# A change to a kernel

A Trainium2 kernel in Tile. Each change is traced through the code before it is run; then its result is given, and at the end why.

## The inputs

From the reference program:

~~~python
D_MODEL = 1024
BATCH = 1
SEQ = 4096
DEPTH = 1
CHUNK = 64
Q_BLOCK = 128
FOX_HEADS = 8
FOX_HEAD_DIM = 64
FOX_WIDTH = FOX_HEADS * FOX_HEAD_DIM
RET_HEADS = 4
RET_HEAD_DIM = 128
RET_WIDTH = RET_HEADS * RET_HEAD_DIM
D_MIX = FOX_WIDTH + RET_WIDTH
SPLIT_SIZES = [FOX_WIDTH, FOX_WIDTH, FOX_WIDTH, FOX_WIDTH, FOX_HEADS, RET_WIDTH, RET_WIDTH, RET_WIDTH, RET_WIDTH]
D_IN = sum(SPLIT_SIZES)
ROPE_BASE = 10000.0
NORM_EPS = 1e-6
GN_EPS = 1e-5
kernel_name = "hybrid_fox_retention_block"
_drawn_inputs = setup_inputs
def setup_inputs(seed: int = 0) -> dict:
    key = jax.random.key(seed)
    kx, kg1, kin, kfb, kout, kg2 = jax.random.split(key, 6)
    x = jax.random.normal(kx, (BATCH, SEQ, D_MODEL), jnp.float32)
    pre_norm_gain = 1.0 + 0.02 * jax.random.normal(kg1, (DEPTH, D_MODEL), jnp.float32)
    w_in = jax.random.normal(kin, (DEPTH, D_MODEL, D_IN), jnp.float32) * (D_MODEL ** -0.5)
    fox_forget_bias = jnp.linspace(1.0, 6.0, FOX_HEADS, dtype=jnp.float32)[None, :] + 0.01 * jax.random.normal(kfb, (DEPTH, FOX_HEADS), jnp.float32)
    w_out = jax.random.normal(kout, (DEPTH, D_MIX, D_MODEL), jnp.float32) * (D_MIX ** -0.5)
    post_norm_gain = 1.0 + 0.02 * jax.random.normal(kg2, (DEPTH, D_MODEL), jnp.float32)
    return {"x": x, "pre_norm_gain": pre_norm_gain, "w_in": w_in, "fox_forget_bias": fox_forget_bias, "w_out": w_out, "post_norm_gain": post_norm_gain}
def setup_inputs(seed=0):
    import zlib
    import numpy as np
    out = dict(_drawn_inputs(seed))
    spreads = {}
    factors = {}
    for name, (base, spread) in spreads.items():
        noise = np.random.default_rng([zlib.crc32(name.encode()), seed]).standard_normal(out[name].shape)
        drawn = base * np.exp(spread * noise) if base else spread * noise
        out[name] = __import__('jax').numpy.asarray(drawn.astype(out[name].dtype))
    for name, factor in factors.items():
        out[name] = (out[name] * factor).astype(out[name].dtype)
    return out
~~~

## The kernel

This version passes the check below. Parts that the changes do not touch are left out, as marked.

~~~python
import math
from contextlib import ExitStack
import concourse.bass as bass
import concourse.tile as tile
from concourse import mybir
from concourse._compat import with_exitstack
F32 = mybir.dt.float32
F32R = mybir.dt.float32r
F16 = mybir.dt.float16
BF16 = mybir.dt.bfloat16
AF = mybir.ActivationFunctionType
ALU = mybir.AluOpType
AX = mybir.AxisListType
D = 1024
KT = 8
FH = 8
RH = 4
NEG = -1.0e30
NORM_EPS = 1e-6
GN_EPS = 1e-5
PSHIFT = 24.0
PASSES = ((0, 0), (0, 1), (1, 0))
COST_MM = 216.0
PLO_POOL = (1,)
# ... lines 25 to 38 left out
):
    nc = tc.nc
    S = x.shape[1]
    NT = S // 128
    NB = S // 512
    x2 = x[0]
    w2 = w_in[0]
    wo2 = w_out[0]
    out2 = out[0]
    KC = max(8, NB + 1)
    BUFS = dict(w=8, xt=8, kc=KC, vt=KC, s4=5, xq=4, lq=2, s2=9, z1=5, pf=2, ph=5, pl=5, sm=13, cc=2, st=2, mx=2, pv=2, gen=2)
    sbp = ctx.enter_context(tc.tile_pool(name="sbp", bufs=1))
    psp = ctx.enter_context(tc.tile_pool(name="psp", bufs=1, space=bass.MemoryType.PSUM))
    drp = ctx.enter_context(tc.tile_pool(name="drp", bufs=1, space=bass.MemoryType.DRAM))
    cnt = [0]
    def SB(tag, shape, dt=F32):
        cnt[0] += 1
        return sbp.tile(shape, dt, tag=tag, name=f"{tag}_{cnt[0]}", bufs=BUFS.get(tag, 1))
    def PS(tag):
        cnt[0] += 1
        return psp.tile([128, 512], F32, tag=tag, name=f"{tag}_{cnt[0]}", bufs=BUFS[tag])
    def DR(name, shape, dt=F32):
        return drp.tile(shape, dt, tag=name, name=name)
    def f32(ap):
        return ap.bitcast(F32)
    def mm(o, lhsT, rhs, start, stop):
        nc.tensor.matmul(out=o, lhsT=lhsT, rhs=rhs, start=start, stop=stop, skip_group_check=True)
    def dma(o, i):
        nc.sync.dma_start(out=o, in_=i)
    chains = []
    def spawn(gen):
        if next(gen, None) is not None:
            chains.append(gen)
    def tick():
        for c in list(chains):
            if next(c, None) is None:
                chains.remove(c)
    def flush():
        while chains:
            tick()
    def tt(o, a, b, op):
        nc.vector.tensor_tensor(out=o, in0=a, in1=b, op=op)
    def ts(o, a, s1, s2, op0, op1):
        nc.vector.tensor_scalar(out=o, in0=a, scalar1=s1, scalar2=s2, op0=op0, op1=op1)
    def stt(o, a, s, b, op0, op1):
        nc.vector.scalar_tensor_tensor(out=o, in0=a, scalar=s, in1=b, op0=op0, op1=op1)
    XT = DR("XT", [NB, KT, 128, 2, 512])
    QL = [DR(f"QL{h}", [2, 64, S]) for h in range(FH)]
    KL = [DR(f"KL{h}", [2, 64, S]) for h in range(FH)]
    CK = DR("CK", [3, FH, S])
    ZO = DR("ZO", [3, 512])
    VD = [DR(f"VD{g}", [4, 128, NT, 129], F16) for g in range(2)]
    ZD = [DR(f"ZD{g}", [4, 128, NT, 64]) for g in range(2)]
    MX = [DR(f"MX{b}", [KT, 128, 4, 128]) for b in range(NB)]
# ... lines 93 to 106 left out
    vsc = [SB(f"vsc{g}", [128, 2]) for g in range(2)]
    state = [SB(f"state{h}", [128, 5, 128]) for h in range(2)]
    def setup():
        dma(gain, pre_gain[0].rearrange("(k p) -> p k", p=128))
        dma(csb, cst[:, 0:NC1])
    def setup2():
        dma(fbb, fbias[0:1, :].to_broadcast([128, FH]))
        nc.vector.memset(nhalf, -0.5)
        nc.vector.memset(onesr, 1.0)
        mk = SB("s2", [128, 2, 128])
        dma(mk, cst[:, NC1 : NC1 + 256].rearrange("p (a i) -> p a i", a=2))
        zo = SB("s2", [3, 512])
        nc.vector.memset(zo, 1.0)
        nc.vector.memset(zo[0:1], 0.0)
        dma(ZO, zo)
        on = SB("s2", [FH, 512])
        nc.vector.memset(on, 1.0)
        for b in range(NB):
            dma(CK[0, :, b * 512 : (b + 1) * 512], on)
        nc.vector.tensor_copy(out=idb, in_=idf)
        nc.vector.tensor_copy(out=maskT, in_=mk[:, 0, :])
        nc.vector.tensor_copy(out=maskM, in_=mk[:, 1, :])
    def w_raw(g, k):
        rows = slice(k * 128, (k + 1) * 128)
        raw = SB("s4", [128, 1024 + (FH if g == 0 else 0)])
        if g == 4:
            dma(raw, wo2[rows, :])
            return raw
        base = 0 if g < 2 else 2048 + FH
        src = w2[rows, base : base + 2048].rearrange("p (s c) -> p s c", s=4)[:, :, (g % 2) * 256 : (g % 2) * 256 + 256]
        if g == 0:
            dma(raw[:, 0:768].rearrange("p (s c) -> p s c", s=3), src[:, 0:3])
            dma(raw[:, 768:776], w2[rows, 2048 : 2048 + FH])
            dma(raw[:, 776:1032], src[:, 3])
        else:
            dma(raw.rearrange("p (s c) -> p s c", s=4), src)
        return raw
    def w_split(g, k, raw):
        wt = SB("w", [128, 2, 1024 + FH], F32R)
        n = raw.shape[1]
        hi, lo = wt[:, 0, 0:n], wt[:, 1, 0:n]
        if g == 4:
            nc.scalar.copy(out=hi, in_=raw)
            tt(lo, raw, f32(hi), ALU.subtract)
        else:
            gk = gain[:, k : k + 1]
            nc.scalar.activation(out=hi, in_=raw, func=AF.Copy, scale=gk)
            stt(lo, raw, gk, f32(hi), ALU.mult, ALU.subtract)
        return wt
    def v_scale(g, W):
        mk = SB("sm", [128, KT])
        for k in range(KT):
            nc.vector.tensor_reduce(out=mk[:, k : k + 1], in_=f32(W[k][:, 0, 512:768]), axis=AX.X, op=ALU.max, apply_absolute_value=True)
            if k + 1 < KT:
                yield 1
        m1 = SB("sm", [128, 1])
        nc.vector.tensor_reduce(out=m1, in_=mk, axis=AX.X, op=ALU.max)
        yield 1
        p = PS("gen")
        nc.tensor.transpose(p[0:1, 0:128], m1, idf)
        m2 = SB("sm", [1, 1])
        nc.vector.tensor_reduce(out=m2, in_=p[0:1, 0:128], axis=AX.X, op=ALU.max)
        yield 1
        ts(m2, m2, 1e-30, 1.0 / 32.0, ALU.max, ALU.mult)
        yield 1
        p2 = PS("gen")
        mm(p2[:, 0:1], onesr, m2, True, True)
        yield 1
        nc.vector.tensor_copy(out=vsc[g][:, 1:2], in_=p2[:, 0:1])
        nc.vector.reciprocal(out=vsc[g][:, 0:1], in_=p2[:, 0:1])
        yield 1
        ts(vsc[g][:, 0:1], vsc[g][:, 0:1], 0.5, None, ALU.mult, ALU.bypass)
    def a_load(b, n0, n1, tag="s4"):
        xs = []
        for t in range(n0, n1):
            xt_ = SB(tag, [128, D])
            dma(xt_, x2[b * 512 + t * 128 : b * 512 + (t + 1) * 128, :])
            xs.append(xt_)
        return xs
    def ptt(o, a, b, op):
        nc.gpsimd.tensor_tensor(out=o, in0=a, in1=b, op=op)
    def rstd_of(ss, n, scale, eps):
        v, r, a = (SB("sm", [128, 4])[:, 0:n] for _ in range(3))
        nc.gpsimd.tensor_scalar(out=v, in0=ss[:, 0:n], scalar1=scale, scalar2=eps, op0=ALU.mult, op1=ALU.add)
        ptt(r, v, nhalf[:, 0:n], ALU.pow)
        ptt(a, r, r, ALU.mult)
        ptt(a, a, v, ALU.mult)
        nc.gpsimd.tensor_scalar(out=a, in0=a, scalar1=-0.5, scalar2=1.5, op0=ALU.mult, op1=ALU.add)
        ptt(r, r, a, ALU.mult)
        return r
    def a_norm(xs):
        n = len(xs)
        ss = SB("sm", [128, 4])
        for t in range(n):
            junk = SB("s2", [128, D], BF16)
            nc.scalar.activation(out=junk, in_=xs[t], func=AF.Square, accum_out=ss[:, t : t + 1])
            yield 1
        r = rstd_of(ss, n, 1.0 / D, NORM_EPS)
        yield 1
        yield 1
        for t in range(n):
            ts(xs[t], xs[t], r[:, t : t + 1], None, ALU.mult, ALU.bypass)
            yield 1
    def split_bank(p, o):
        nc.scalar.copy(out=o[:, 0, :], in_=p)
        tt(o[:, 1, :], p, f32(o[:, 0, :]), ALU.subtract)
    def a_k(b, xs, t0, k, X):
        if t0 == 0:
            X.append(SB("kc" if b % 2 == 0 else "xt", [128, 2, 512], F32R))
        o = X[k]
        n = len(xs)
        p = PS("gen")
        for t in range(n):
            nc.tensor.transpose(p[:, t * 128 : (t + 1) * 128], xs[t][:, k * 128 : (k + 1) * 128], idf)
        sl = slice(t0 * 128, (t0 + n) * 128)
        nc.scalar.copy(out=o[:, 0, sl], in_=p[:, 0 : n * 128])
        yield 1
        tt(o[:, 1, sl], p[:, 0 : n * 128], f32(o[:, 0, sl]), ALU.subtract)
        if t0 + n == 4:
            for _ in range(3):
                yield 1
            dma(XT[b, k], f32(o))
    def xt_load(b, k):
        o = SB("xt", [128, 2, 512], F32R)
        dma(f32(o), XT[b, k])
        return o
    def unit(outs, lhs, rhss):
        for k in range(KT):
            for i, (pw, px) in enumerate(PASSES):
                for o, r in zip(outs, rhss):
                    mm(o, lhs(k, pw, px), r(k, pw, px), k == 0 and i == 0, k == KT - 1 and i == 2)
            yield k
    def unit_T(W, X, col, p):
        return unit([p], lambda k, pw, px: W[k][:, pw, col : col + 128], [lambda k, pw, px: X[k][:, px, :]])
    def unit_N(W, X, t, cols, ps):
        return unit(
            ps,
            lambda k, pw, px: X[k][:, px, t * 128 : (t + 1) * 128],
            [lambda k, pw, px, c=c: W[k][:, pw, c[0] : c[1]] for c in cols],
        )
    def evac_qk(p, g, b, j):
# ... lines 248 to 254 left out
        yield 1
        tt(lo, p, f32(hi), ALU.subtract)
        for _ in range(3):
            yield 1
        dst = QL if j < 2 else KL
        sl = slice(b * 512, (b + 1) * 512)
        for a in range(2):
            h = 4 * g + 2 * (j % 2) + a
            ps = slice(a * 64, (a + 1) * 64)
            if g == 0:
                dma(dst[h][ih, :, sl], f32(hi[ps]))
                dma(dst[h][1 - ih, :, sl], f32(lo[ps]))
            else:
                dma(dst[h][:, :, sl].rearrange("w p t -> p w t"), f32(st[ps]))
    def fox_stage():
        vst = SB("s4", [128, 4, 4, 129], F16)
        nc.gpsimd.memset(vst[:, :, :, 64:65], 1.0)
        return vst, [None]
    def evac_vz(pv_, pz, g, b, t, vst, zst, pf_=None, ff=None):
        if t % 2 == 0:
            zst[0] = SB("s2", [128, 4, 2, 64])
        zs = zst[0]
        f = vsc[g][:, 0:1]
        pvh = pv_.rearrange("p (h d) -> p h d", h=4)
        nc.scalar.activation(out=vst[:, :, t, 0:64], in_=pvh, func=AF.Copy, scale=f)
        th = SB("z1", [128, 256])
        nc.scalar.activation(out=th, in_=pz, func=AF.Tanh, scale=0.5)
        if pf_ is not None:
            tt(ff[:, t, :], pf_, fbb, ALU.add)
        yield 1
        stt(vst[:, :, t, 65:129], pvh, f, vst[:, :, t, 0:64], ALU.mult, ALU.subtract)
        stt(zs[:, :, t % 2, :], th.rearrange("p (h d) -> p h d", h=4), 1.0, pz.rearrange("p (h d) -> p h d", h=4), ALU.add, ALU.mult)
        for _ in range(3):
            yield 1
        if t % 2:
            dma(ZD[g][:, :, 4 * b + t - 1 : 4 * b + t + 1, :].rearrange("h p t d -> p h (t d)"), zs.rearrange("p h t d -> p h (t d)"))
        if t == 3:
            dma(VD[g][:, :, 4 * b : 4 * b + 4, :].rearrange("h p t d -> p h (t d)"), vst.rearrange("p h t d -> p h (t d)"))
    def forget_block(b, ff):
        n = 4 * FH
        f = ff.rearrange("p t h -> p (t h)")
        a = SB("sm", [128, n])
        e = SB("sm", [128, n])
        y = SB("sm", [128, n])
        q = SB("sm", [128, n])
        y2 = SB("sm", [128, n])
        yield 1
        yield 1
        stt(a, f, -1.0, f, ALU.mult, ALU.min)
        yield 1
        nc.scalar.activation(out=e, in_=a, func=AF.Exp)
        yield 1
        ts(y, e, 2.0, None, ALU.add, ALU.bypass)
        yield 1
        nc.vector.reciprocal(out=y, in_=y)
        yield 1
        tt(y, y, e, ALU.mult)
        yield 1
        tt(y2, y, y, ALU.mult)
        yield 1
        ts(q, y2, 1.0 / 17.0, None, ALU.mult, ALU.bypass)
        for c in (15.0, 13.0, 11.0, 9.0, 7.0, 5.0, 3.0):
            yield 1
            stt(q, q, 1.0 / c, y2, ALU.add, ALU.mult)
        yield 1
        stt(q, q, 1.0, y, ALU.add, ALU.mult)
        ts(a, f, 0.0, None, ALU.min, ALU.bypass)
        yield 1
        lf = SB("sm", [128, 4, FH])
        stt(lf.rearrange("p t h -> p (t h)"), q, -2.0, a, ALU.mult, ALU.add)
        yield 1
        yield 1
        p = PS("gen")
        for t in range(4):
            mm(p[0:FH, t * 128 : (t + 1) * 128], lf[:, t, :], tri, t == 0, t == 3)
        yield 1
        c = SB("s2", [FH, 512])
        carry = carries[-1]
        for t in range(4):
            sl = slice(t * 128, (t + 1) * 128)
            if t == 0 and carry is None:
                nc.vector.tensor_copy(out=c[:, sl], in_=p[0:FH, sl])
            else:
                prev = carry[:, 511:512] if t == 0 else c[:, t * 128 - 1 : t * 128]
                ts(c[:, sl], p[0:FH, sl], prev, None, ALU.add, ALU.bypass)
            yield 1
        carries.append(c)
        hi, lo = SB("xq", [FH, 512], F32R), SB("lq", [FH, 512], F32R)
        nc.scalar.activation(out=hi, in_=c, func=AF.Copy, scale=-8.0)
        yield 1
        stt(lo, c, -8.0, f32(hi), ALU.mult, ALU.subtract)
        for _ in range(3):
            yield 1
        dma(CK[1, :, b * 512 : (b + 1) * 512], f32(hi))
        dma(CK[2, :, b * 512 : (b + 1) * 512], f32(lo))
    carries = [None]
    def phase_f0():
        setup()
        xs = a_load(0, 0, 4, "xt")
        raws = [w_raw(0, 0), w_raw(0, 1)]
        setup2()
        spawn(a_norm(xs))
        flush()
        W = []
        X = []
        banks = [PS("st"), PS("st"), PS("mx"), PS("mx")]
        units = []
        vs = v_scale(0, W)
        for k in range(KT):
            W.append(w_split(0, k, raws[k]))
            if k + 2 < KT:
                raws.append(w_raw(0, k + 2))
            spawn(a_k(0, xs, 0, k, X))
            tick()
            if k == 0:
                units = [unit_T(W, X, j * 128, banks[j]) for j in range(4)]
            for u in units:
                next(u)
            next(vs)
        chains.append(vs)
        for j in range(4):
            spawn(evac_qk(banks[j], 0, 0, j))
            tick()
        for b in range(NB):
            more = b + 1 < NB
            nX = []
            todo = []
            if more:
                xa = a_load(b + 1, 0, 2)
                xb = a_load(b + 1, 2, 4)
                todo = [(xa, 0, k) for k in range(KT)] + [(xb, 2, k) for k in range(KT)]
            ff = SB("sm", [128, 4, FH])
            ticks = [0 if b else 16]
            def f0_tick():
                ticks[0] += 1
                n = ticks[0]
                tick()
                if more:
                    if n == 9 or (b == 0 and n == 17):
                        spawn(a_norm(xa))
                    if n == 18:
                        spawn(a_norm(xb))
                    if n >= 28 and (n % 2 == 0 or b == 0) and todo:
                        xs, t0, k = todo.pop(0)
                        spawn(a_k(b + 1, xs, t0, k, nX))
            if b:
                for j in range(4):
                    p = PS("st")
                    for k in unit_T(W, X, j * 128, p):
                        f0_tick()
                    spawn(evac_qk(p, 0, b, j))
            vst, zst = fox_stage()
            if not more:
                flush()
                attn_prologue()
            for t in range(4):
                pa = PS("mx")
                pb = PS("pv")
                last = not more and t == 3
                for k in unit_N(W, X, t, ((512, 776), (776, 1032)), [pa[:, 0:264], pb[:, 0:256]]):
                    f0_tick()
                    if last:
                        f1.pre(k)
                spawn(evac_vz(pa[:, 0:256], pb[:, 0:256], 0, b, t, vst, zst, pa[:, 256:264], ff))
            assert not todo
            spawn(forget_block(b, ff))
            X = nX
        flush()
    class Group:
        def __init__(self, g):
            self.g = g
            self.W, self.X, self.raws = [], [], []
            self.done = 0
        def pre(self, k):
            self.raws.append(w_raw(self.g, k))
            if k >= 1:
                self.W.append(w_split(self.g, k - 1, self.raws[k - 1]))
            if self.g < 4:
                self.X.append(xt_load(0, k))
        def finish_pre(self):
            for k in (KT - 1,):
                self.W.append(w_split(self.g, k, self.raws[k]))
    f1, r0, r1, og = Group(1), Group(2), Group(3), Group(4)
    nxt_group = {1: r0, 2: r1, 3: og}
    def group_blocks(G):
        X = G.X
        for b in range(NB):
            nX = []
            def hook(k, b=b, nX=nX):
                if b + 1 < NB:
                    nX.append(xt_load(b + 1, k))
                else:
                    nxt_group[G.g].pre(k)
            yield b, X, hook
            G.done = b + 1
            X = nX
    def fill_f1():
        G = f1
        G.finish_pre()
        W = G.W
        yield 10000.0
        spawn(v_scale(1, W))
        for b, X, hook in group_blocks(G):
            for j in range(4):
                p = PS("gen")
                for k in unit_T(W, X, j * 128, p):
                    yield 3 * COST_MM
                spawn(evac_qk(p, 1, b, j))
            vst, zst = fox_stage()
            for t in range(4):
                p = PS("gen")
                for k in unit_N(W, X, t, ((512, 1024),), [p]):
                    if t == 3:
                        hook(k)
                    yield 3 * COST_MM
                spawn(evac_vz(p[:, 0:256], p[:, 256:512], 1, b, t, vst, zst))
    def rope_evac(p, rp, o):
        t2 = SB("s2", [128, 512])
        tt(o, p, rp[:, 0, :], ALU.mult)
        yield 1
        tt(t2[0:64], p[64:128], rp[0:64, 1, :], ALU.mult)
        yield 1
        tt(t2[64:128], p[0:64], rp[64:128, 1, :], ALU.mult)
        yield 1
        tt(o, o, t2, ALU.add)
    def group_norm(o, b, h, zz):
        o3 = o.rearrange("p (c i) -> p c i", c=4)
        mv = SB("sm", [128, 4, 2])
        bs = SB("sm", [128, 4, 6])
        yield 1
        for c in range(4):
            nc.vector.bn_stats(out=bs[:, c, :], in_=o3[:, c, :])
            if c % 2:
                yield 1
        for c in range(4):
            nc.vector.bn_aggr(out=mv[:, c, :], in_=bs[:, c, :])
        yield 1
        r = rstd_of(mv[:, :, 1], 4, 1.0, epsp[:, h : h + 1])
        for _ in range(3):
            yield 1
        for c in range(4):
            ts(o3[:, c, :], o3[:, c, :], mv[:, c, 0:1], r[:, c : c + 1], ALU.subtract, ALU.mult)
            if c % 2:
                yield 1
        stt(o3, o3, 0.5, zz, ALU.mult, ALU.mult)
        yield 1
        yield 1
        dma(MX[b][4 + h], o3)
    def retention(b, g, hh, qT, kT, vt, zt):
        h = 2 * (g - 2) + hh
        cd = chunk_decay[h]
        cs = [slice(c * 128, (c + 1) * 128) for c in range(4)]
        vh = slice(hh * 128, (hh + 1) * 128)
        pt = PS("gen")
        for c in range(4):
            nc.tensor.transpose(pt[:, cs[c]], kT[:, cs[c]], idf)
        yield 4 * 109
        kd = SB("s2", [128, 512])
        nc.scalar.activation(out=kd, in_=pt, func=AF.Copy, scale=kdec[:, h : h + 1])
        yield 0
        psc = PS("gen")
        for c in range(4):
            mm(psc[:, cs[c]], kT[:, cs[c]], qT[:, cs[c]], c == 0, c == 3)
        yield 4 * 218
        sT = SB("s2", [128, 512])
        tt(
            sT.rearrange("p (c i) -> p c i", c=4),
            psc.rearrange("p (c i) -> p c i", c=4),
            dpt[:, h : h + 1, :].to_broadcast([128, 4, 128]),
            ALU.mult,
        )
        yield 0
        pu = PS("gen")
        for c in range(4):
            mm(pu[:, cs[c]], kd[:, cs[c]], vt[:, c, vh], c == 0, c == 3)
        yield 4 * 218
        sa = state[hh]
        sl5 = [(4 * b + c) % 5 for c in range(5)]
        if b == 0:
            nc.vector.memset(sa[:, 0, :], 0.0)
        for c in range(4):
            stt(sa[:, sl5[c + 1], :], sa[:, sl5[c], :], cd, pu[:, cs[c]], ALU.mult, ALU.add)
        yield 0
        po = PS("gen")
        for c in range(4):
            mm(po[:, cs[c]], sT[:, cs[c]], vt[:, c, vh], c == 0, False)
            mm(po[:, cs[c]], qT[:, cs[c]], sa[:, sl5[c], :], False, c == 3)
        yield 8 * 218
        o = SB("s2", [128, 512])
        nc.scalar.copy(out=o, in_=po)
        spawn(group_norm(o, b, h, zt[:, :, vh]))
        yield 0
    def evac_r(p, t, vt, zt):
        nc.scalar.copy(out=vt[:, t, :], in_=p[:, 0:256])
        th = SB("z1", [128, 256])
        nc.scalar.activation(out=th, in_=p[:, 256:512], func=AF.Tanh, scale=0.5)
        yield 1
        stt(zt[:, t, :], th, 1.0, p[:, 256:512], ALU.add, ALU.mult)
    def fill_r(G):
        g = G.g
        G.finish_pre()
        W = G.W
        yield 10000.0
        rets = []
        def pump(k):
            if k not in (3, 4, 6, 7):
                return 0
            while rets:
                c = next(rets[0], None)
                if c is not None:
                    return c
                rets.pop(0)
            return 0
        for b, X, hook in group_blocks(G):
            vt = SB("s4", [128, 4, 256])
            zt = SB("s4", [128, 4, 256])
            for t in range(4):
                p = PS("gen")
                for k in unit_N(W, X, t, ((512, 1024),), [p]):
                    yield 3 * COST_MM + pump(k)
                spawn(evac_r(p, t, vt, zt))
                if t == 2:
                    rp = SB("s4", [128, 2, 512])
                    dma(rp, rope[b])
            for hh in range(2):
                qk = []
                for j in (hh, 2 + hh):
                    p = PS("gen")
                    for k in unit_T(W, X, j * 128, p):
                        if j == 3:
                            hook(k)
                        yield 3 * COST_MM + pump(k)
                    o = SB("s2", [128, 512])
                    spawn(rope_evac(p, rp, o))
                    qk.append(o)
                rets.append(retention(b, g, hh, qk[0], qk[1], vt, zt))
        for _ in range(3):
            yield 1000.0
        while rets:
            yield 1000.0 + pump(3)
    items = [(h, qb) for h in range(FH) for qb in range(NB)]
    attn_done = {}
    chunks = {}
    chunk_list = [(h, c) for h in range(FH) for c in range(NB)]
    need_f1 = [lambda n: None]
    def load_chunk(h, c):
        if h >= 4:
            need_f1[0](c + 1)
        kc = SB("kc", [128, 2, 512], F32R)
        sl = slice(c * 512, (c + 1) * 512)
        dma(f32(kc[:, 0, :]), KL[h].rearrange("w p t -> (w p) t")[:, sl])
        dma(f32(kc[0:3, 1, :]), CK[:, h, sl])
        dma(f32(kc[3:67, 1, :]), KL[h][0, :, sl])
        vt = SB("vt", [128, 4, 129], F16)
        dma(vt, VD[h // 4][h % 4, :, 4 * c : 4 * c + 4, :])
        chunks[h, c] = (kc, vt)
    xqs = {}
    lqs = {}
    def load_x(n):
        if n >= len(items):
            return
        h, qb = items[n]
        if h >= 4:
            need_f1[0](qb + 1)
        xq = SB("xq", [128, 512], F32R)
        sl = slice(qb * 512, (qb + 1) * 512)
        dma(f32(xq[0:3, :]), ZO)
        dma(f32(xq[3:67, :]), QL[h][1, :, sl])
        xqs[n] = xq
    def load_lq(n):
        if n >= len(items):
            return
        h, qb = items[n]
        lq = SB("lq", [128, 512], F32R)
        dma(f32(lq), QL[h].rearrange("w p t -> (w p) t")[:, qb * 512 : (qb + 1) * 512])
        z = SB("z1", [128, 4, 64])
        dma(z, ZD[h // 4][h % 4, :, 4 * qb : 4 * qb + 4, :])
        lqs[n] = (lq, z)
    def max_tiles(n):
        if n >= len(items):
            return
        h, qb = items[n]
        xq = xqs[n]
        mrow = SB("mrow", [128, 4, NB])
        for t in range(4):
            for c in range(qb + 1):
                kc, _ = chunks[h, c]
                diag = c == qb
                w = 128 * (t + 1) if diag else 512
                wm = max(w, 256)
                p = PS("mx")
                mm(p[:, 0:wm], xq[0:67, t * 128 : (t + 1) * 128], kc[0:67, 1, 0:wm], True, not diag)
                if diag:
                    mm(p[:, w - 128 : w], idb, maskM, False, True)
                nc.vector.tensor_reduce(out=mrow[:, t, c : c + 1], in_=p[:, 0:w], axis=AX.X, op=ALU.max)
                yield 1
        spawn(max_row(xq, mrow, qb))
    def max_row(xq, mrow, qb):
        m4 = SB("sm", [128, 4])
        nc.vector.tensor_reduce(out=m4, in_=mrow[:, :, 0 : qb + 1], axis=AX.X, op=ALU.max, negate=True)
        for _ in range(3):
            yield 1
        p = PS("mx")
        for t in range(4):
            nc.tensor.transpose(p[0:1, t * 128 : (t + 1) * 128], m4[:, t : t + 1], idf)
        yield 1
        ts(xq[0:1, :], p[0:1, :], PSHIFT, None, ALU.add, ALU.bypass)
    def drain(gen):
        for _ in gen:
            pass
    cpos = [0]
    def attn_prologue():
        if NB > 2:
            for i in range(NB - 2):
                load_chunk(*chunk_list[i])
            cpos[0] = NB - 2
    def attention():
        while cpos[0] < min(len(chunk_list), BUFS["kc"]):
            load_chunk(*chunk_list[cpos[0]])
            cpos[0] += 1
        for n in range(4):
            load_x(n)
        for n in range(2):
            load_lq(n)
        drain(max_tiles(0))
        drain(max_tiles(1))
        flush()
        pvq = []
        LAG = 3
        def plo(kt):
            return nc.gpsimd.tensor_tensor if PLO_POOL[kt % len(PLO_POOL)] else nc.vector.tensor_tensor
        def emit_pv():
            it, kt, i, ph, pl, first, last = pvq.pop(0)
            h, qb = items[it["n"]]
            _, vt = chunks_use[it["n"], kt]
            if first:
                it["acc"] = [PS("pv"), PS("pv")]
            for t in range(max(0, i), 4):
                a = it["acc"][t // 2]
                o = (t % 2) * 256
                sl = slice(t * 128, (t + 1) * 128)
                v = vt[:, kt % 4, :]
                if first and t % 2 == 0:
                    mm(a[:, o : o + 129], ph[:, sl], v, True, False)
                    mm(a[:, o : o + 65], pl[:, sl], v[:, 0:65], False, i == t)
                else:
                    mm(a[:, o : o + 65], pl[:, sl], v[:, 0:65], False, False)
                    mm(a[:, o : o + 129], ph[:, sl], v, False, i == t)
            if qb == NB - 1 and kt % 4 == 3 and cpos[0] < len(chunk_list):
                load_chunk(*chunk_list[cpos[0]])
                cpos[0] += 1
            if i == 1 or last:
                b = 0 if i == 1 else 1
                if b == 0:
                    it["ac"] = SB("s2", [128, 4, 129])
                nc.scalar.copy(
                    out=it["ac"][:, 2 * b : 2 * b + 2, :],
                    in_=it["acc"][b].rearrange("p (t d) -> p t d", t=2)[:, :, 0:129],
                )
            if last:
                spawn(finish_item(it))
        def finish_item(it):
            h, qb = items[it["n"]]
            ac = it["ac"]
            z = it["z"]
# ... lines 720 to 729 left out
            for _ in range(3):
                yield 1
            dma(MX[qb][h // 2][:, :, (h % 2) * 64 : (h % 2) * 64 + 64], o)
            attn_done[h, qb] = True
        chunks_use = {}
        for n, (h, qb) in enumerate(items):
            xq = xqs.pop(n)
            lq, z = lqs.pop(n)
            it = dict(n=n, z=z)
            mg = max_tiles(n + 2)
            nm = 4 * (items[n + 2][1] + 1) + 1 if n + 2 < len(items) else 0
            steps = 4 * (qb + 1)
            em = 0
            for kt in range(steps):
                c, kk = kt // 4, kt % 4
                kc, vt = chunks[h, c]
                chunks_use[n, kt] = (kc, vt)
                i = kt - 4 * qb
                q0 = max(0, i) * 128
                qm = min(q0, 256)
                st = PS("st")
                mm(st[:, qm:512], kc[0:67, 1, kk * 128 : (kk + 1) * 128], xq[0:67, qm:512], True, False)
                mm(st[:, qm:512], kc[:, 0, kk * 128 : (kk + 1) * 128], lq[:, qm:512], False, i < 0)
                if i >= 0:
                    mm(st[:, q0 : q0 + 128], idb, maskT, False, True)
                pf = SB("pf", [128, 512])
                ph = SB("ph", [128, 512], F16)
                pl = SB("pl", [128, 512], F16)
                nc.scalar.activation(out=pf[:, q0:512], in_=st[:, q0:512], func=AF.Exp, scale=0.125)
                nc.scalar.activation(out=ph[:, q0:512], in_=st[:, q0:512], func=AF.Exp, scale=0.125)
                plo(kt)(out=pl[:, q0:512], in0=pf[:, q0:512], in1=ph[:, q0:512], op=ALU.subtract)
                pvq.append((it, kt, i, ph, pl, kt == 0, kt == steps - 1))
                tgt = (nm * (kt + 1)) // steps
                while em < tgt:
                    em += 1
                    next(mg, None)
                if kt % 2 and len(pvq) > LAG:
                    emit_pv()
                    emit_pv()
                yield 1000.0 * (512 - q0) / 512
            drain(mg)
            load_x(n + 4)
            load_lq(n + 2)
        while pvq:
            emit_pv()
    def fill_o():
        G = og
        G.finish_pre()
        W = G.W
        gb = SB("s4", [128, D])
        dma(gb, post_gain[0:1, :].to_broadcast([128, D]))
        yield 10000.0
        banks = [0]
        def bank():
            banks[0] += 1
            return PS("gen" if attn_alive[0] else ("gen", "st", "mx")[banks[0] % 3])
        def load_mx(n):
            mxt = SB("s4", [128, KT, 128])
            dma(mxt, MX[n // 4][:, :, n % 4, :].rearrange("e p d -> p e d"))
            mxs[n] = mxt
        def ready(n):
            return all((h, n // 4) in attn_done for h in range(FH))
        def fetch(n):
            while len(mxs) < 2 and mpos[0] < NT and mpos[0] <= n and ready(mpos[0]):
                load_mx(mpos[0])
                mpos[0] += 1
        mxs = {}
        mpos = [0]
        def prep(n):
            mxt = mxs.pop(n)
            X = []
            for half in range(2):
                p = bank()
                for e in range(4):
                    nc.tensor.transpose(p[:, e * 128 : (e + 1) * 128], mxt[:, half * 4 + e, :], idf)
                o = SB("xt", [128, 2, 512], F32R)
                split_bank(p, o)
                X += [o[:, :, e * 128 : (e + 1) * 128] for e in range(4)]
                yield 440
            Xs[n] = X
        def o_half(p, y, ss, hf, gb):
            junk = SB("s2", [128, 512], BF16)
            nc.scalar.activation(out=junk, in_=p, func=AF.Square, accum_out=ss[:, hf : hf + 1])
            tt(y[:, hf * 512 : (hf + 1) * 512], p, gb[:, hf * 512 : (hf + 1) * 512], ALU.mult)
            yield 1
        def o_final(y, ss, xr, r0_):
            yield 1
            ptt(ss[:, 2:3], ss[:, 0:1], ss[:, 1:2], ALU.add)
            r = rstd_of(ss[:, 2:3], 1, 1.0 / D, NORM_EPS)
            for _ in range(3):
                yield 1
            stt(y, y, r[:, 0:1], xr, ALU.mult, ALU.add)
            yield 1
            dma(out2[r0_ : r0_ + 128, :], y)
        Xs = {}
        for n in range(NT):
# ... lines 826 to 838 left out
            X = Xs.pop(n)
            nxt = None
            for hf in range(2):
# ... lines 842 to 849 left out
                ):
                    yield 3 * COST_MM
                    if nxt is not None and k in (1, 4):
                        yield next(nxt)
                spawn(o_half(p, y, ss, hf, gb))
            if nxt is not None:
                next(nxt, None)
            spawn(o_final(y, ss, xr, r0_))
        flush()
    attn_alive = [True]
    def fillers():
        yield from fill_f1()
        yield from fill_r(r0)
        yield from fill_r(r1)
        yield from fill_o()
    with tc.manual_schedule():
        phase_f0()
        fg = fillers()
        alive = [True]
        def step_fill():
            try:
                tick()
                return next(fg)
            except StopIteration:
                alive[0] = False
                return -1
        def need(n):
            while f1.done < n and alive[0]:
                step_fill()
            flush()
        need_f1[0] = need
        RATIO = 1.18
        credit = 0.0
        for c in attention():
            tick()
            credit = min(credit + c * RATIO, 4000.0)
            while credit > 0 and alive[0]:
                u = step_fill()
                if u < 0:
                    break
                credit -= u
        attn_alive[0] = False
        flush()
        while alive[0]:
            if step_fill() < 0 and alive[0]:
# ... lines 895 to 904 left out
    rope = np.ascontiguousarray(tab.reshape(2, 128, S // 512, 512).transpose(2, 1, 0, 3))
# ... lines 906 to 913 left out
        same = (ii // 64) == (jj // 64)
# ... lines 915 to 923 left out
_INS = ["x", "pre_norm_gain", "w_in", "fox_forget_bias", "w_out", "post_norm_gain"]
def kernel(**inputs):
# ... lines 926 to 933 left out
    rope, cst, decay = _constants(shape[1])
    named = [(n, inputs[n]) for n in _INS] + [("rope", rope), ("cst", cst)]
    for name, a in named:
        a = _np.ascontiguousarray(a)
        arrays[f"in_{name}_dram"] = a
        args.append(nc.dram_tensor(f"in_{name}_dram", a.shape, _mybir.dt.from_np(a.dtype), kind="ExternalInput").ap())
    out = nc.dram_tensor("out_0_dram", shape, _mybir.dt.from_np(_np.dtype("float32")), kind="ExternalOutput").ap()
# ... lines 941 to 945 left out
~~~

## The check

Each version is built for the chip and then run in the instruction-level simulator with its race detector on. The run must end, and the outputs must be finite and agree with the reference within bounds. A version can fail by a data race, a semaphore race, a deadlock, NaN or inf, wrong values, a read of memory that it has not written, or a refusal by the build. The simulator fills memory that was never written with NaN and refuses most reads of bytes that still belong to an earlier tile. Tile gives a tile its slot at its first write; tiles of one tag take their slots in the order in which the code first writes them, while other ready work may be reordered; a deadlock over slots is found when the kernel is built. The race detector takes semaphore waits and drains, with what follows from them, as order. Queue order serves between TensorE's matmuls and transposes, except in the row-tile case below; on another engine it does not order a compute instruction's write after an earlier compute instruction's read, whatever the distance. It also counts as data races, when nothing orders them, two engines on one PSUM bank and 32-partition quadrant, reads included; two matmuls from different row tiles of one tiling mode into one bank and quadrant; and two Pool instructions in which different Q7 cores both read or both write the same 16 partitions, the cores being counted from each operand's start partition. A wait on an engine's compute instruction covers its earlier compute instructions. Most reads of SBUF or PSUM bytes last written under another tensor's name are refused, padding included.

## Change 1, to the kernel above

~~~diff
--- before.py
+++ after.py
@@ -46,7 +46,7 @@
     wo2 = w_out[0]
     out2 = out[0]
     KC = max(8, NB + 1)
-    BUFS = dict(w=8, xt=8, kc=KC, vt=KC, s4=5, xq=4, lq=2, s2=9, z1=5, pf=2, ph=5, pl=5, sm=13, cc=2, st=2, mx=2, pv=2, gen=2)
+    BUFS = dict(w=8, xt=8, kc=KC, vt=KC, s4=5, xq=4, lq=2, s2=9, z1=5, pf=2, ph=5, pl=5, sm=13, cc=2, st=4, pv=2, gen=2)
     sbp = ctx.enter_context(tc.tile_pool(name="sbp", bufs=1))
     psp = ctx.enter_context(tc.tile_pool(name="psp", bufs=1, space=bass.MemoryType.PSUM))
     drp = ctx.enter_context(tc.tile_pool(name="drp", bufs=1, space=bass.MemoryType.DRAM))
@@ -73,6 +73,11 @@
         for c in list(chains):
             if next(c, None) is None:
                 chains.remove(c)
+    done = set()
+    def until(key):
+        while key not in done:
+            assert chains, key
+            tick()
     def flush():
         while chains:
             tick()
@@ -176,6 +181,7 @@
         nc.vector.reciprocal(out=vsc[g][:, 0:1], in_=p2[:, 0:1])
         yield 1
         ts(vsc[g][:, 0:1], vsc[g][:, 0:1], 0.5, None, ALU.mult, ALU.bypass)
+        done.add(("vsc", g))
     def a_load(b, n0, n1, tag="s4"):
         xs = []
         for t in range(n0, n1):
@@ -194,7 +200,7 @@
         nc.gpsimd.tensor_scalar(out=a, in0=a, scalar1=-0.5, scalar2=1.5, op0=ALU.mult, op1=ALU.add)
         ptt(r, r, a, ALU.mult)
         return r
-    def a_norm(xs):
+    def a_norm(xs, key):
         n = len(xs)
         ss = SB("sm", [128, 4])
         for t in range(n):
@@ -206,6 +212,8 @@
         yield 1
         for t in range(n):
             ts(xs[t], xs[t], r[:, t : t + 1], None, ALU.mult, ALU.bypass)
+            if t == n - 1:
+                done.add(key)
             yield 1
     def split_bank(p, o):
         nc.scalar.copy(out=o[:, 0, :], in_=p)
@@ -215,6 +223,7 @@
             X.append(SB("kc" if b % 2 == 0 else "xt", [128, 2, 512], F32R))
         o = X[k]
         n = len(xs)
+        until(("a", b, t0))
         p = PS("gen")
         for t in range(n):
             nc.tensor.transpose(p[:, t * 128 : (t + 1) * 128], xs[t][:, k * 128 : (k + 1) * 128], idf)
@@ -223,6 +232,7 @@
         yield 1
         tt(o[:, 1, sl], p[:, 0 : n * 128], f32(o[:, 0, sl]), ALU.subtract)
         if t0 + n == 4:
+            done.add(("x", b, k))
             for _ in range(3):
                 yield 1
             dma(XT[b, k], f32(o))
@@ -266,6 +276,7 @@
                 dma(dst[h][1 - ih, :, sl], f32(lo[ps]))
             else:
                 dma(dst[h][:, :, sl].rearrange("w p t -> p w t"), f32(st[ps]))
+        stored.add((j, g, b))
     def fox_stage():
         vst = SB("s4", [128, 4, 4, 129], F16)
         nc.gpsimd.memset(vst[:, :, :, 64:65], 1.0)
@@ -274,6 +285,7 @@
         if t % 2 == 0:
             zst[0] = SB("s2", [128, 4, 2, 64])
         zs = zst[0]
+        until(("vsc", g))
         f = vsc[g][:, 0:1]
         pvh = pv_.rearrange("p (h d) -> p h d", h=4)
         nc.scalar.activation(out=vst[:, :, t, 0:64], in_=pvh, func=AF.Copy, scale=f)
@@ -289,6 +301,7 @@
         if t % 2:
             dma(ZD[g][:, :, 4 * b + t - 1 : 4 * b + t + 1, :].rearrange("h p t d -> p h (t d)"), zs.rearrange("p h t d -> p h (t d)"))
         if t == 3:
+            stored.add(("v", g, b))
             dma(VD[g][:, :, 4 * b : 4 * b + 4, :].rearrange("h p t d -> p h (t d)"), vst.rearrange("p h t d -> p h (t d)"))
     def forget_block(b, ff):
         n = 4 * FH
@@ -339,7 +352,7 @@
                 ts(c[:, sl], p[0:FH, sl], prev, None, ALU.add, ALU.bypass)
             yield 1
         carries.append(c)
-        hi, lo = SB("xq", [FH, 512], F32R), SB("lq", [FH, 512], F32R)
+        hi, lo = SB("s2", [FH, 512], F32R), SB("s2", [FH, 512], F32R)
         nc.scalar.activation(out=hi, in_=c, func=AF.Copy, scale=-8.0)
         yield 1
         stt(lo, c, -8.0, f32(hi), ALU.mult, ALU.subtract)
@@ -347,17 +360,19 @@
             yield 1
         dma(CK[1, :, b * 512 : (b + 1) * 512], f32(hi))
         dma(CK[2, :, b * 512 : (b + 1) * 512], f32(lo))
+        stored.add(("c", b))
     carries = [None]
+    stored = set()
     def phase_f0():
         setup()
         xs = a_load(0, 0, 4, "xt")
         raws = [w_raw(0, 0), w_raw(0, 1)]
         setup2()
-        spawn(a_norm(xs))
+        spawn(a_norm(xs, ("a", 0, 0)))
         flush()
         W = []
         X = []
-        banks = [PS("st"), PS("st"), PS("mx"), PS("mx")]
+        banks = [PS("st"), PS("st"), PS("st"), PS("st")]
         units = []
         vs = v_scale(0, W)
         for k in range(KT):
@@ -368,6 +383,7 @@
             tick()
             if k == 0:
                 units = [unit_T(W, X, j * 128, banks[j]) for j in range(4)]
+            until(("x", 0, k))
             for u in units:
                 next(u)
             next(vs)
@@ -391,13 +407,15 @@
                 tick()
                 if more:
                     if n == 9 or (b == 0 and n == 17):
-                        spawn(a_norm(xa))
+                        spawn(a_norm(xa, ("a", b + 1, 0)))
                     if n == 18:
-                        spawn(a_norm(xb))
+                        spawn(a_norm(xb, ("a", b + 1, 2)))
                     if n >= 28 and (n % 2 == 0 or b == 0) and todo:
                         xs, t0, k = todo.pop(0)
                         spawn(a_k(b + 1, xs, t0, k, nX))
             if b:
+                for k in range(KT):
+                    until(("x", b, k))
                 for j in range(4):
                     p = PS("st")
                     for k in unit_T(W, X, j * 128, p):
@@ -406,9 +424,9 @@
             vst, zst = fox_stage()
             if not more:
                 flush()
-                attn_prologue()
+                load_ready()
             for t in range(4):
-                pa = PS("mx")
+                pa = PS("st")
                 pb = PS("pv")
                 last = not more and t == 3
                 for k in unit_N(W, X, t, ((512, 776), (776, 1032)), [pa[:, 0:264], pb[:, 0:256]]):
@@ -419,7 +437,6 @@
             assert not todo
             spawn(forget_block(b, ff))
             X = nX
-        flush()
     class Group:
         def __init__(self, g):
             self.g = g
@@ -452,10 +469,11 @@
         G = f1
         G.finish_pre()
         W = G.W
-        yield 10000.0
-        spawn(v_scale(1, W))
+        yield 20000.0
         for b, X, hook in group_blocks(G):
             for j in range(4):
+                if b == 0 and j == 1:
+                    spawn(v_scale(1, W))
                 p = PS("gen")
                 for k in unit_T(W, X, j * 128, p):
                     yield 3 * COST_MM
@@ -468,7 +486,7 @@
                         hook(k)
                     yield 3 * COST_MM
                 spawn(evac_vz(p[:, 0:256], p[:, 256:512], 1, b, t, vst, zst))
-    def rope_evac(p, rp, o):
+    def rope_evac(p, rp, o, key):
         t2 = SB("s2", [128, 512])
         tt(o, p, rp[:, 0, :], ALU.mult)
         yield 1
@@ -477,6 +495,7 @@
         tt(t2[64:128], p[0:64], rp[64:128, 1, :], ALU.mult)
         yield 1
         tt(o, o, t2, ALU.add)
+        done.add(key)
     def group_norm(o, b, h, zz):
         o3 = o.rearrange("p (c i) -> p c i", c=4)
         mv = SB("sm", [128, 4, 2])
@@ -505,6 +524,8 @@
         cd = chunk_decay[h]
         cs = [slice(c * 128, (c + 1) * 128) for c in range(4)]
         vh = slice(hh * 128, (hh + 1) * 128)
+        until(("rope", g, b, hh))
+        until(("rope", g, b, 2 + hh))
         pt = PS("gen")
         for c in range(4):
             nc.tensor.transpose(pt[:, cs[c]], kT[:, cs[c]], idf)
@@ -556,9 +577,11 @@
         W = G.W
         yield 10000.0
         rets = []
+        fresh = [None]
         def pump(k):
-            if k not in (3, 4, 6, 7):
+            if k not in (3, 4, 6, 7) or (rets and rets[0] is fresh[0] and k < 6):
                 return 0
+            fresh[0] = None
             while rets:
                 c = next(rets[0], None)
                 if c is not None:
@@ -585,21 +608,33 @@
                             hook(k)
                         yield 3 * COST_MM + pump(k)
                     o = SB("s2", [128, 512])
-                    spawn(rope_evac(p, rp, o))
+                    spawn(rope_evac(p, rp, o, ("rope", g, b, j)))
                     qk.append(o)
                 rets.append(retention(b, g, hh, qk[0], qk[1], vt, zt))
+                fresh[0] = rets[-1]
         for _ in range(3):
             yield 1000.0
         while rets:
-            yield 1000.0 + pump(3)
+            yield 1000.0 + pump(6)
     items = [(h, qb) for h in range(FH) for qb in range(NB)]
     attn_done = {}
     chunks = {}
     chunk_list = [(h, c) for h in range(FH) for c in range(NB)]
-    need_f1 = [lambda n: None]
+    def is_stored(h, b):
+        g = h // 4
+        return all(x in stored for x in [("c", b), ("v", g, b)] + [(j, g, b) for j in range(4)])
+    freed = [0]
+    def load_ready():
+        while cpos[0] < min(len(chunk_list), BUFS["kc"] + freed[0]) and is_stored(*chunk_list[cpos[0]]):
+            load_chunk(*chunk_list[cpos[0]])
+            cpos[0] += 1
+    def get_chunk(h, c):
+        while (h, c) not in chunks:
+            if not is_stored(h, c):
+                push(h)
+            load_ready()
+        return chunks[h, c]
     def load_chunk(h, c):
-        if h >= 4:
-            need_f1[0](c + 1)
         kc = SB("kc", [128, 2, 512], F32R)
         sl = slice(c * 512, (c + 1) * 512)
         dma(f32(kc[:, 0, :]), KL[h].rearrange("w p t -> (w p) t")[:, sl])
@@ -614,8 +649,8 @@
         if n >= len(items):
             return
         h, qb = items[n]
-        if h >= 4:
-            need_f1[0](qb + 1)
+        while not is_stored(h, qb):
+            push(h)
         xq = SB("xq", [128, 512], F32R)
         sl = slice(qb * 512, (qb + 1) * 512)
         dma(f32(xq[0:3, :]), ZO)
@@ -638,47 +673,40 @@
         mrow = SB("mrow", [128, 4, NB])
         for t in range(4):
             for c in range(qb + 1):
-                kc, _ = chunks[h, c]
+                kc, _ = get_chunk(h, c)
                 diag = c == qb
                 w = 128 * (t + 1) if diag else 512
                 wm = max(w, 256)
-                p = PS("mx")
+                p = PS("st")
                 mm(p[:, 0:wm], xq[0:67, t * 128 : (t + 1) * 128], kc[0:67, 1, 0:wm], True, not diag)
                 if diag:
                     mm(p[:, w - 128 : w], idb, maskM, False, True)
                 nc.vector.tensor_reduce(out=mrow[:, t, c : c + 1], in_=p[:, 0:w], axis=AX.X, op=ALU.max)
                 yield 1
-        spawn(max_row(xq, mrow, qb))
-    def max_row(xq, mrow, qb):
+        spawn(max_row(n, xq, mrow, qb))
+    def max_row(n, xq, mrow, qb):
         m4 = SB("sm", [128, 4])
         nc.vector.tensor_reduce(out=m4, in_=mrow[:, :, 0 : qb + 1], axis=AX.X, op=ALU.max, negate=True)
-        for _ in range(3):
-            yield 1
-        p = PS("mx")
+        for _ in range(5):
+            yield 1
+        p = PS("st")
         for t in range(4):
             nc.tensor.transpose(p[0:1, t * 128 : (t + 1) * 128], m4[:, t : t + 1], idf)
         yield 1
         ts(xq[0:1, :], p[0:1, :], PSHIFT, None, ALU.add, ALU.bypass)
+        done.add(("m", n))
     def drain(gen):
         for _ in gen:
             pass
     cpos = [0]
-    def attn_prologue():
-        if NB > 2:
-            for i in range(NB - 2):
-                load_chunk(*chunk_list[i])
-            cpos[0] = NB - 2
     def attention():
-        while cpos[0] < min(len(chunk_list), BUFS["kc"]):
-            load_chunk(*chunk_list[cpos[0]])
-            cpos[0] += 1
+        load_ready()
         for n in range(4):
             load_x(n)
         for n in range(2):
             load_lq(n)
         drain(max_tiles(0))
         drain(max_tiles(1))
-        flush()
         pvq = []
         LAG = 3
         def plo(kt):
@@ -700,9 +728,9 @@
                 else:
                     mm(a[:, o : o + 65], pl[:, sl], v[:, 0:65], False, False)
                     mm(a[:, o : o + 129], ph[:, sl], v, False, i == t)
-            if qb == NB - 1 and kt % 4 == 3 and cpos[0] < len(chunk_list):
-                load_chunk(*chunk_list[cpos[0]])
-                cpos[0] += 1
+            if qb == NB - 1 and kt % 4 == 3:
+                freed[0] += 1
+            load_ready()
             if i == 1 or last:
                 b = 0 if i == 1 else 1
                 if b == 0:
@@ -736,13 +764,14 @@
             xq = xqs.pop(n)
             lq, z = lqs.pop(n)
             it = dict(n=n, z=z)
+            until(("m", n))
             mg = max_tiles(n + 2)
             nm = 4 * (items[n + 2][1] + 1) + 1 if n + 2 < len(items) else 0
             steps = 4 * (qb + 1)
             em = 0
             for kt in range(steps):
                 c, kk = kt // 4, kt % 4
-                kc, vt = chunks[h, c]
+                kc, vt = get_chunk(h, c)
                 chunks_use[n, kt] = (kc, vt)
                 i = kt - 4 * qb
                 q0 = max(0, i) * 128
@@ -760,13 +789,15 @@
                 plo(kt)(out=pl[:, q0:512], in0=pf[:, q0:512], in1=ph[:, q0:512], op=ALU.subtract)
                 pvq.append((it, kt, i, ph, pl, kt == 0, kt == steps - 1))
                 tgt = (nm * (kt + 1)) // steps
+                cost = 2 * (512 - qm) * 0.42 + (56 if i >= 0 else 0)
                 while em < tgt:
                     em += 1
-                    next(mg, None)
+                    cost += 216 * (next(mg, None) or 0)
                 if kt % 2 and len(pvq) > LAG:
-                    emit_pv()
-                    emit_pv()
-                yield 1000.0 * (512 - q0) / 512
+                    for _ in range(2):
+                        cost += 88 * (4 - max(0, pvq[0][2]))
+                        emit_pv()
+                yield cost
             drain(mg)
             load_x(n + 4)
             load_lq(n + 2)
@@ -782,7 +813,7 @@
         banks = [0]
         def bank():
             banks[0] += 1
-            return PS("gen" if attn_alive[0] else ("gen", "st", "mx")[banks[0] % 3])
+            return PS("gen" if attn_alive[0] else ("gen", "st", "st")[banks[0] % 3])
         def load_mx(n):
             mxt = SB("s4", [128, KT, 128])
             dma(mxt, MX[n // 4][:, :, n % 4, :].rearrange("e p d -> p e d"))
@@ -862,22 +893,22 @@
         yield from fill_r(r0)
         yield from fill_r(r1)
         yield from fill_o()
+    fg = fillers()
+    alive = [True]
+    def step_fill():
+        try:
+            tick()
+            return next(fg)
+        except StopIteration:
+            alive[0] = False
+            return -1
+    def push(h):
+        if h < 4 or not alive[0]:
+            tick()
+        else:
+            step_fill()
     with tc.manual_schedule():
         phase_f0()
-        fg = fillers()
-        alive = [True]
-        def step_fill():
-            try:
-                tick()
-                return next(fg)
-            except StopIteration:
-                alive[0] = False
-                return -1
-        def need(n):
-            while f1.done < n and alive[0]:
-                step_fill()
-            flush()
-        need_f1[0] = need
         RATIO = 1.18
         credit = 0.0
         for c in attention():
~~~

### Trace

1. Hunks in order.
- `BUFS`: `mx` goes and `st=4`; PSUM becomes 4+2+2 banks.
- `done`/`until`: a trace-time flag set, and a loop that ticks until a key appears.
- `v_scale`, `a_norm`, `a_k`, `rope_evac`, `max_row`: publish keys. `a_k`, `evac_vz`, `retention`, `attention` and `phase_f0` wait on them.
- `evac_qk`, `evac_vz`, `forget_block`: fill `stored`.
- `forget_block`: `hi, lo` move from `xq`/`lq` to `s2`.
- `phase_f0`: banks and `pa` use `st`; the final `flush()` goes; `attn_prologue` becomes `load_ready`.
- `fill_f1`: first yield 20000, and `v_scale` spawned at `j == 1`.
- `pump`: a `fresh` gate; `pump(6)` at the tail.
- `is_stored`, `load_ready`, `get_chunk`, `push` replace `need_f1`; `max_row` waits five yields; costs are recomputed.

2. Banks. The old sum 2+2+2+2 and the new sum 4+2+2 are both 8 banks, the PSUM size in the Trainium skill's PSUM page. Does any `PS("mx")` survive and miss in `BUFS`? The printed users (`banks`, `pa`, `max_tiles`, `max_row`, `bank`) are all rewritten. Parts of `finish_item` and `fill_o` are left out and cannot be judged.

3. Can `until` re-enter a running generator? `tick` advances members of `chains`. In `a_k` and `evac_vz` the `until` stands before the first `yield`, so it runs inside `spawn`, before `chains.append(gen)`. `retention` runs from `pump` inside `fg`, which is not in `chains`. `attention` is not in `chains` either. `push` runs `next(fg)` only from `attention` or its `max_tiles`, never from inside `fg`. No re-entry.

4. Can `assert chains, key` fire? Keys for `a_k`: block 0 uses `("a", 0, 0)`, flushed before use. Block b+1 uses `("a", b+1, 0)` and `("a", b+1, 2)`, matching `todo` t0 values 0 and 2. For b=0, n starts at 17, so both norms spawn at 17 and 18; `a_k` begins at n=28. There are 21 calls for 16 items at b=0, and even n from 28 to 64 give 19 later. `("x", b, k)` is added when `t0 + n == 4`, true for 0+4 and 2+2; the first-half split was spawned earlier and runs earlier. `("rope", g, b, j)` covers j = hh and 2+hh, the two keys awaited. `("m", n)` is spawned by `max_tiles(n)`, drained before item n. Each key is published or still held by a chain member.

5. `v_scale(1)` at j=1. The spawn does k=0; seven ticks reach the `m1` reduction, so its first `gen` bank comes around the end of unit j=1. Banks: j0 A, j1 B, transpose A, then j2 wants whichever of the two frees first. The second evacuation of j1 (`tt(lo, p, ...)`) is emitted one tick after j2's first matmul. Is that a cycle? It sits on VectorE behind `ts(m2, ...)`, whose input is the transpose already issued before j2. Nothing before it on VectorE needs j2, so B frees. `p2` takes a freed bank after the `m2` reduction. The scale is ready well before unit t=0, and `until(("vsc", g))` enforces it.

6. Is `stored` set too early? In `evac_vz`, `stored.add(("v", g, b))` precedes `dma(VD...)`, but no `yield` lies between, so no load can be traced in the gap. The ZD stores of t=1 and t=3 precede it. The `evac_qk` and `forget_block` adds follow their stores. Thus a DRAM reader is always traced after its writer, and Tile derives the wait from that.

7. Removed flush after `phase_f0`. At the last block (b=7), `flush()` then `load_ready()` loads chunks (0,0) to (0,6): block 6's forget chain is finished and `("c", 7)` is absent. Seven `kc` tiles against nine slots; the X tiles of block 6 in `kc` have no later reader, and block 7's X is in `xt`. In `attention`, `load_x(0..3)` touches blocks 0 to 3, stored. Chunk (0,7) first matters for `max_tiles(7)` at item 5; `get_chunk` ticks until `("c", 7)` exists.

8. Can `get_chunk` spin on a stored chunk because of `BUFS["kc"] + freed[0]`? The limit is 9+freed. Item (0,6) needs index 8, allowed. Item (0,7) prefetches (1,1), index 9, needing freed ≥ 1. `nm` = 9 and `steps` = 32, so the second prefetch step falls at kt=7, where 9*8//32 = 2. The queue keeps two entries after each odd step: kt=3 emits 0 and 1, kt=5 emits 2 and 3, so freed is 1 before kt=7. For head h everything shifts by 8. At item (h,0), kt=0, freed is 8h−1, the limit 8h+8, and the largest need 8h+2. No spin. For h ≥ 4 unstored chunks call `push`, which runs the filler and ticks.

9. Score ordering. Removing `flush()` after the two drains leaves `max_row` pending. Is `xq[0:1]` overwritten after the score matmul was traced? `until(("m", n))` precedes item n's loop, and `done.add(("m", n))` follows the `ts`. Closed.

10. Shared `st` ring. `max_row` holds a bank from its transposes until the next tick, where `ts` is emitted. Meanwhile one score bank and up to four max banks may be requested (item qb=0: 13 over 4 steps). Would PE block? Slots come from a free pool, so three banks circulate, each with its Exp or reduction emitted at once. Previously one bank circulated among two for the max tiles. In `phase_f0`, four banks are held together, then each is evacuated with a tick before `pa` is needed.

11. `pump`. `retention` alternates PE and reader across eight yields. A fresh one starts at k=6: pt 6, kd 7; psc 3, sT 4; pu 6, state 7; then po 3, o 4. The next head's pt falls at 6. Each `gen` bank is thus read in the same unit it was filled. With rets=[ret0, ret1] the gate is inactive because `rets[0]` is not `fresh[0]`; `until` covers the ropes anyway. The tail's `pump(6)` passes the gate, so `while rets` ends.

12. `s2`, nine slots. After unit j=3: q0, k0, q1, k1, t2, sT make six, plus `ac` and possibly a hidden temporary of `finish_item`. That fits nine. In `phase_f0`: previous c, c, hi, lo and one or two `zs` and `junk`; the tiles of `evac_qk` are partly left out. `hi` and `lo` are fully written on 8 partitions before the DMA reads them, in 2048 bytes against the 2064 of `ac`. Taking them out of `xq` removes a competitor of `load_x`.

13. `s4`, five slots. Head 1's `group_norm` now reads `zt(b)` near t=3 of block b+1. Live then: vt and zt of both blocks and the new `rp`, five, since the old `rp` ended with `rope_evac`. In the last block vt, zt, rp and two raws make five. It fits exactly.

14. Weighing. No fault was found. The riskiest new access is the traced-early load of chunks and score reads after the flushes vanished; `is_stored` and `until(("m", n))` close it. What remains is slot pressure in `s2`/`s4` and left-out lines. The forecast is a pass.

Verdict before the run: it passes the check (chance of passing: 77 in 100).

### Result

The version passed the check.

## Why change 1 passed

A near version deadlocked:

~~~text
DeadlockException: Deadlock detected!
Tile xq_832_5066 (needed by I-5068, InstActivation from kernel.py::345) is waiting for a slot of tag 'xq' of pool 'sbp' (bufs=4); all of that tag's slots are held by xq_683_4550, xq_684_4553, xq_741_4745, xq_802_4967.
Tile st_845_5111 (needed by I-5112, InstMatmult from kernel.py::65) is waiting for a slot of tag 'st' of pool 'psp' (bufs=4); all of that tag's slots are held by st_834_5069, st_836_5084, st_840_5093, st_841_5102.
If the tiles on a line above must be live at the same time, raise bufs= for their tag or give some of them another tag.
  line 955, in kernel: with _tile.TileContext(nc) as tc:
~~~

From that version to this one (the hunks that bear on the fault; 18 others are left out):

~~~diff
--- before.py
+++ after.py
@@ -342,5 +353,5 @@
             yield 1
         carries.append(c)
-        hi, lo = SB("xq", [FH, 512], F32R), SB("lq", [FH, 512], F32R)
+        hi, lo = SB("s2", [FH, 512], F32R), SB("s2", [FH, 512], F32R)
         nc.scalar.activation(out=hi, in_=c, func=AF.Copy, scale=-8.0)
         yield 1
~~~

The place most easily broken is the last `forget_block`, still pending once `phase_f0` loses its closing `flush()`. In the near version it took `hi, lo = SB("xq", [FH, 512], F32R), SB("lq", [FH, 512], F32R)`, while `load_x` keeps four `xq` tiles ahead. The message shows it: `xq_832`, wanted by the activation I-5068, finds all four `xq` slots held, and a matmul then finds all four `st` slots held.

The spacing of the held names (683, 684, 741, 802) suits `load_x` of items 2 to 5, with `hi` reached during item 2. This pairing is likely, since the message names no items. Item 2's `xq` is freed only after its score matmuls. These need `st` banks, whose Exp follows the waiting activation on ScalarE; VectorE's `stt(lo, ...)` also needs `hi`. That closes the cycle.

The passing version writes `hi, lo = SB("s2", [FH, 512], F32R), SB("s2", [FH, 512], F32R)`, so this chain no longer waits for an `xq` or `lq` tile that attention holds; it shares `s2` with `ac`, but that tag has nine slots. In the kernel before the change, the closing `flush()` of `phase_f0` finished the chain before `load_x` ran. The rule, a tile waits while its tag's slots are all held, comes from the message. No run of the move to `s2` without the `until` waits is shown.

On a chip. No chip run of this version is shown, and a pass in the simulator leaves that open.

The trace in hindsight. The forecast was right. Step 7 followed the removed `flush()` and step 12 noted that leaving `xq` "removes a competitor of `load_x`"; neither followed that competition to the slot cycle.

Step 7 is false in "`get_chunk` ticks until `("c", 7)` exists": `load_x(7)`, at the end of item 3, already waits for `is_stored(0, 7)`, before item 5.

Step 10 is false in "up to four max banks": the 13 calls trace 12 tiles, three per step; the thirteenth takes no max bank: it spawns `max_row` and ends the generator.

Steps 12 and 13 each count one tile too many by the schedule of step 11. After unit j=3, `k0` has no later reader, since `psc` was traced at k=3 of that unit, so five are live and not six. Near t=3 of block b+1, `vt` of block b has none either, since `po` of head 1 was traced at k=3 of t=2, before the new `rp`, so four are live and not five.

The result settles the slot doubts on `s2`, `s4`, `st` and `gen` for the build. Steps 2 and 12 leaned on left-out lines of `finish_item`, `fill_o` and `evac_qk`.

To carry over. When a `flush()` is removed so that a pending chain overlaps a later phase, list the tags that chain still has to take and check whether the later phase holds all their slots while its own progress waits behind the chain on the same engine.
